# The modulated RMS norm redistributed between ScalarE and VectorE through the two `hf` buffers, with the semaphore declarations regrouped

A Trainium2 kernel in raw Bass, reviewed for correctness before it was run.

## The reference

~~~python
import math
import jax, jax.numpy as jnp
from jax import lax
import numpy as np
D_MODEL = 1024
BATCH = 1
SEQ = 128
DEPTH = 4
DEC_BATCH = 1
DEC_SEQ = 512
PAST_LEN = 256
GRID_W = 64
N_MIXERS = 3
N_POOL = (DEPTH + 2) // 3
N_HGRN = (DEPTH + 1) // 3
N_DIFF = DEPTH // 3
POOL_WINDOWS = (2, 4, 8, 16)
POOL_GROUP = D_MODEL // len(POOL_WINDOWS)
HGRN_EXPAND = 128
HGRN_HEADS = D_MODEL // HGRN_EXPAND
HGRN_DK = HGRN_EXPAND
HGRN_DV = D_MODEL // HGRN_HEADS
CHUNK = 32
DIFF_HEAD_DIM = 64
DIFF_HEADS = D_MODEL // (2 * DIFF_HEAD_DIM)
Q_BLOCK = 128
ROPE_BASE = 10000.0
D_FF = ((8 * D_MODEL // 3) + 127) // 128 * 128
CONV_W = 3
EPS = 1e-6
kernel_name = 'hybrid_diffusion_pool_hgrn2_diffattn_step'
F32 = jnp.float32
def rms_norm(x, g):
    xf = x.astype(F32)
    y = xf * lax.rsqrt(jnp.mean(xf * xf, axis=-1, keepdims=True) + EPS)
    return (y * g.astype(F32)).astype(x.dtype)
def modulation(cond, w, b, dtype):
    m = jax.nn.silu(cond.astype(F32)) @ w.astype(F32) + b.astype(F32)
    return [a[:, None, :].astype(dtype) for a in jnp.split(m, 6, axis=-1)]
def box_mean_1d(x, w, axis):
    n = x.shape[axis]
    cs = jnp.cumsum(x.astype(F32), axis=axis)
    cs = jnp.concatenate([jnp.zeros_like(lax.slice_in_dim(cs, 0, 1, axis=axis)), cs], axis=axis)
    t = jnp.arange(n)
    lo = jnp.clip(t - w // 2, 0, n)
    hi = jnp.clip(t + w // 2, 0, n)
    s = jnp.take(cs, hi, axis=axis) - jnp.take(cs, lo, axis=axis)
    shape = [1] * x.ndim
    shape[axis] = n
    return s / (hi - lo).astype(F32).reshape(shape)
def pool_mixer(h, rows, cols, w_pool, scale):
    bsz, n, _ = h.shape
    hg = h.reshape(bsz, rows, cols, len(POOL_WINDOWS), POOL_GROUP)
    outs = []
    for g, w in enumerate(POOL_WINDOWS):
        xg = hg[..., g, :]
        m = box_mean_1d(box_mean_1d(xg, w, 1), w, 2)
        outs.append(m - xg.astype(F32))
    d = jnp.stack(outs, axis=3)
    y = jnp.einsum('brwgi,gio->brwgo', d, w_pool.astype(F32))
    return (y.reshape(bsz, n, D_MODEL) * scale.astype(F32)).astype(h.dtype)
def conv_ffn(h, rows, cols, w_up, conv_w, conv_b, w_down):
    bsz, n, _ = h.shape
    u = (h @ w_up).reshape(bsz, rows, cols, 2 * D_FF)
    u = lax.conv_general_dilated(u, conv_w[:, :, None, :].astype(u.dtype), window_strides=(1, 1),
                                 padding='SAME', dimension_numbers=('NHWC', 'HWIO', 'NHWC'),
                                 feature_group_count=2 * D_FF) + conv_b
    a, v = jnp.split(u, 2, axis=-1)
    return (jax.nn.silu(a) * v).reshape(bsz, n, D_FF) @ w_down
def gla_scan(q, k, v, logf, s0):
    bsz, n, nh, _ = q.shape
    nc = n // CHUNK
    def chunks(a):
        return a.reshape(bsz, nc, CHUNK, nh, a.shape[-1]).transpose(1, 0, 3, 2, 4)
    lower = jnp.tril(jnp.ones((CHUNK, CHUNK), dtype=bool))[:, :, None]
    def step(state, inp):
        qc, kc, vc, fc = inp
        cum = jnp.cumsum(fc, axis=2)
        rel = cum[:, :, :, None, :] - cum[:, :, None, :, :]
        decay = jnp.exp(jnp.where(lower, rel, -jnp.inf))
        scores = jnp.einsum('bhtc,bhsc,bhtsc->bhts', qc, kc, decay)
        out = (jnp.einsum('bhts,bhsv->bhtv', scores, vc)
               + jnp.einsum('bhtc,bhcv->bhtv', qc * jnp.exp(cum), state))
        last = cum[:, :, -1:, :]
        state = (jnp.exp(last[:, :, 0, :])[..., None] * state
                 + jnp.einsum('bhsc,bhsv->bhcv', kc * jnp.exp(last - cum), vc))
        return state, out
    state, out = lax.scan(step, s0, (chunks(q), chunks(k), chunks(v), chunks(logf)))
    return out.transpose(1, 0, 3, 2, 4).reshape(bsz, n, nh, v.shape[-1]), state
def hgrn_mixer(h, w_in, lb_param, layer_idx, norm_g, w_out, s0):
    bsz, n, _ = h.shape
    q, iv, g, zf, zb = jnp.split((h @ w_in).astype(F32), 5, axis=-1)
    lbs = jax.nn.softmax(lb_param.astype(F32), axis=1)
    lbs = jnp.cumsum(lbs, axis=1) - lbs[:, :1]
    lb = lbs[:, layer_idx].reshape(2, HGRN_HEADS, HGRN_DK)
    def heads(a):
        return a.reshape(bsz, n, HGRN_HEADS, -1)
    q, iv, g = heads(q), heads(iv), heads(g)
    f_fw = lb[0] + (1.0 - lb[0]) * jax.nn.sigmoid(heads(zf))
    f_bw = lb[1] + (1.0 - lb[1]) * jax.nn.sigmoid(heads(zb))
    s0 = s0.astype(F32)
    o_fw, s_fw = gla_scan(q, 1.0 - f_fw, iv, jnp.log(f_fw), s0[:, 0])
    def rev(a):
        return a[:, ::-1]
    o_bw, s_bw = gla_scan(rev(q), rev(1.0 - f_bw), rev(iv), rev(jnp.log(f_bw)), s0[:, 1])
    o = rms_norm(o_fw + rev(o_bw), norm_g) * jax.nn.silu(g)
    y = o.reshape(bsz, n, D_MODEL) @ w_out.astype(F32)
    return y.astype(h.dtype), jnp.stack([s_fw, s_bw], axis=1)
def axial_rope(x):
    n = x.shape[1]
    t = jnp.arange(n)
    half = DIFF_HEAD_DIM // 2
    nf = half // 2
    inv = ROPE_BASE ** (-jnp.arange(nf, dtype=F32) / nf)
    def rot(xa, pos):
        ang = pos.astype(F32)[:, None] * inv
        cos = jnp.cos(ang)[None, :, None, None, :]
        sin = jnp.sin(ang)[None, :, None, None, :]
        x1, x2 = jnp.split(xa.astype(F32), 2, axis=-1)
        return jnp.concatenate([x1 * cos - x2 * sin, x2 * cos + x1 * sin], axis=-1)
    out = jnp.concatenate([rot(x[..., :half], t // GRID_W), rot(x[..., half:], t % GRID_W)], axis=-1)
    return out.astype(x.dtype)
def diff_attention(q, k, v, lam):
    bsz, nq = q.shape[:2]
    nb = nq // Q_BLOCK
    qb = q.astype(F32).reshape(bsz, nb, Q_BLOCK, DIFF_HEADS, 2, DIFF_HEAD_DIM).transpose(1, 0, 2, 3, 4, 5)
    kf, vf = k.astype(F32), v.astype(F32)
    scale = DIFF_HEAD_DIM ** -0.5
    def block(qi):
        p = jax.nn.softmax(jnp.einsum('bqhcd,bkhcd->bhcqk', qi, kf) * scale, axis=-1)
        w = p[:, :, 0] - lam * p[:, :, 1]
        return jnp.einsum('bhqk,bkhe->bqhe', w, vf)
    out = lax.map(block, qb)
    return out.transpose(1, 0, 2, 3, 4).reshape(bsz, nq, DIFF_HEADS, 2 * DIFF_HEAD_DIM)
def trunk_layer(x, cond, i, p, rows, cols, cache):
    sh1, sc1, gt1, sh2, sc2, gt2 = modulation(cond, p['ada_w'][i], p['ada_b'][i], x.dtype)
    h = rms_norm(x, p['norm1'][i]) * (1 + sc1) + sh1
    kind, j = i % N_MIXERS, i // N_MIXERS
    produced = None
    bsz, n, _ = x.shape
    if kind == 0:
        y = pool_mixer(h, rows, cols, p['pool_w'][j], p['pool_scale'][j])
    elif kind == 1:
        if cache is None:
            s0 = jnp.zeros((bsz, 2, HGRN_HEADS, HGRN_DK, HGRN_DV), F32)
        else:
            s0 = cache['state_hgrn'][:, j]
        y, produced = hgrn_mixer(h, p['hgrn_w_in'][j], p['hgrn_lb'], i, p['hgrn_norm'][j],
                                 p['hgrn_w_out'][j], s0)
    else:
        q, k, v = jnp.split(h @ p['diff_w_in'][j], 3, axis=-1)
        q = q.reshape(bsz, n, DIFF_HEADS, 2, DIFF_HEAD_DIM)
        k = k.reshape(bsz, n, DIFF_HEADS, 2, DIFF_HEAD_DIM)
        v = v.reshape(bsz, n, DIFF_HEADS, 2 * DIFF_HEAD_DIM)
        if cache is None:
            produced = (k, v)
        else:
            q, k = axial_rope(q), axial_rope(k)
            k = jnp.concatenate([cache['cache_k'][:, j].astype(k.dtype), k], axis=1)
            v = jnp.concatenate([cache['cache_v'][:, j].astype(v.dtype), v], axis=1)
        lam_init = 0.8 - 0.6 * math.exp(-0.3 * i)
        lp = p['diff_lambda'][j].astype(F32)
        lam = jnp.exp(jnp.sum(lp[0] * lp[1])) - jnp.exp(jnp.sum(lp[2] * lp[3])) + lam_init
        o = diff_attention(q, k, v, lam)
        o = rms_norm(o, p['diff_subln'][j]) * (1.0 - lam_init)
        y = o.reshape(bsz, n, D_MODEL) @ p['diff_w_out'][j].astype(F32)
    x = x + gt1 * y.astype(x.dtype)
    h = rms_norm(x, p['norm2'][i]) * (1 + sc2) + sh2
    f = conv_ffn(h, rows, cols, p['ffn_w_up'][i], p['ffn_conv_w'][i], p['ffn_conv_b'][i], p['ffn_w_down'][i])
    x = x + gt2 * f.astype(x.dtype)
    return x, produced
def setup_inputs(seed: int = 0) -> dict:
    key = jax.random.key(seed)
    ks = jax.random.split(key, 32)
    nrm = jax.random.normal
    d = D_MODEL
    return {
        'x_prompt': nrm(ks[0], (BATCH, SEQ, d), F32),
        'x_sample': nrm(ks[1], (DEC_BATCH, DEC_SEQ, d), F32),
        'state_hgrn': nrm(ks[2], (DEC_BATCH, N_HGRN, 2, HGRN_HEADS, HGRN_DK, HGRN_DV), F32),
        'cache_k': nrm(ks[3], (DEC_BATCH, N_DIFF, PAST_LEN, DIFF_HEADS, 2, DIFF_HEAD_DIM), F32),
        'cache_v': nrm(ks[4], (DEC_BATCH, N_DIFF, PAST_LEN, DIFF_HEADS, 2 * DIFF_HEAD_DIM), F32),
        'c': nrm(ks[5], (DEC_BATCH, d), F32),
        'c_ctx': nrm(ks[6], (d,), F32),
        'ada_w': nrm(ks[7], (DEPTH, d, 6 * d), F32) * (0.5 * d ** -0.5),
        'ada_b': nrm(ks[8], (DEPTH, 6 * d), F32) * 0.01,
        'norm1': 1.0 + 0.02 * nrm(ks[9], (DEPTH, d), F32),
        'norm2': 1.0 + 0.02 * nrm(ks[10], (DEPTH, d), F32),
        'final_norm': 1.0 + 0.02 * nrm(ks[11], (d,), F32),
        'pool_w': nrm(ks[12], (N_POOL, len(POOL_WINDOWS), POOL_GROUP, POOL_GROUP), F32) * POOL_GROUP ** -0.5,
        'pool_scale': 1.0 + 0.02 * nrm(ks[13], (N_POOL, d), F32),
        'hgrn_w_in': nrm(ks[14], (N_HGRN, d, 5 * d), F32) * d ** -0.5,
        'hgrn_lb': nrm(ks[15], (2, DEPTH, d), F32) * 0.5,
        'hgrn_norm': 1.0 + 0.02 * nrm(ks[16], (N_HGRN, HGRN_DV), F32),
        'hgrn_w_out': nrm(ks[17], (N_HGRN, d, d), F32) * d ** -0.5,
        'diff_w_in': nrm(ks[18], (N_DIFF, d, 3 * d), F32) * d ** -0.5,
        'diff_lambda': nrm(ks[19], (N_DIFF, 4, DIFF_HEAD_DIM), F32) * 0.1,
        'diff_subln': 1.0 + 0.02 * nrm(ks[20], (N_DIFF, 2 * DIFF_HEAD_DIM), F32),
        'diff_w_out': nrm(ks[21], (N_DIFF, d, d), F32) * d ** -0.5,
        'ffn_w_up': nrm(ks[22], (DEPTH, d, 2 * D_FF), F32) * d ** -0.5,
        'ffn_conv_w': nrm(ks[23], (DEPTH, CONV_W, CONV_W, 2 * D_FF), F32) * (1.0 / CONV_W),
        'ffn_conv_b': nrm(ks[24], (DEPTH, 2 * D_FF), F32) * 0.01,
        'ffn_w_down': nrm(ks[25], (DEPTH, D_FF, d), F32) * D_FF ** -0.5,
    }
def reference(x_prompt, x_sample, state_hgrn, cache_k, cache_v, c, c_ctx, ada_w, ada_b, norm1, norm2,
              final_norm, pool_w, pool_scale, hgrn_w_in, hgrn_lb, hgrn_norm, hgrn_w_out, diff_w_in,
              diff_lambda, diff_subln, diff_w_out, ffn_w_up, ffn_conv_w, ffn_conv_b, ffn_w_down):
    p = dict(ada_w=ada_w, ada_b=ada_b, norm1=norm1, norm2=norm2, pool_w=pool_w, pool_scale=pool_scale,
             hgrn_w_in=hgrn_w_in, hgrn_lb=hgrn_lb, hgrn_norm=hgrn_norm, hgrn_w_out=hgrn_w_out,
             diff_w_in=diff_w_in, diff_lambda=diff_lambda, diff_subln=diff_subln, diff_w_out=diff_w_out,
             ffn_w_up=ffn_w_up, ffn_conv_w=ffn_conv_w, ffn_conv_b=ffn_conv_b, ffn_w_down=ffn_w_down)
    cache = dict(state_hgrn=state_hgrn, cache_k=cache_k, cache_v=cache_v)
    ctx_cond = c_ctx[None, :]
    rows = x_sample.shape[1] // GRID_W
    xp, xs = x_prompt, x_sample
    states, keys, vals = [], [], []
    for i in range(DEPTH):
        xp, produced = trunk_layer(xp, ctx_cond, i, p, 1, xp.shape[1], None)
        if i % N_MIXERS == 1:
            states.append(produced)
        elif i % N_MIXERS == 2:
            keys.append(produced[0])
            vals.append(produced[1])
        xs, _ = trunk_layer(xs, c, i, p, rows, GRID_W, cache)
    y_prompt = rms_norm(xp, final_norm)
    y_sample = rms_norm(xs, final_norm)
    new_state_hgrn = jnp.stack(states, axis=1)
    new_cache_k = jnp.stack(keys, axis=1)
    new_cache_v = jnp.stack(vals, axis=1)
    return (y_prompt, y_sample, new_state_hgrn, new_cache_k, new_cache_v)
_drawn_inputs = setup_inputs
def setup_inputs(seed=0):
    import zlib
    import numpy as np
    out = dict(_drawn_inputs(seed))
    spreads = {}
    factors = {'state_hgrn': 3.899,
     'norm2': 5.27,
     'final_norm': 7.848,
     'pool_scale': 6.048,
     'hgrn_norm': 33.468,
     'diff_lambda': 4.461,
     'diff_subln': 63.87,
     'ffn_conv_b': 8.0}
    for name, (base, spread) in spreads.items():
        noise = np.random.default_rng([zlib.crc32(name.encode()), seed]).standard_normal(out[name].shape)
        drawn = base * np.exp(spread * noise) if base else spread * noise
        out[name] = __import__('jax').numpy.asarray(drawn.astype(out[name].dtype))
    for name, factor in factors.items():
        out[name] = (out[name] * factor).astype(out[name].dtype)
    return out
~~~

## The kernel before

This version passed the check below.

Parts that the change does not touch are left out, as marked.

~~~python
from contextlib import ExitStack
import math
import concourse.bass as bass
from concourse import mybir
F32 = mybir.dt.float32
F32R = mybir.dt.float32r
U32 = mybir.dt.uint32
ACT = mybir.ActivationFunctionType
ALU = mybir.AluOpType
AX = mybir.AxisListType
P = 128
D_MODEL = 1024
KT = D_MODEL // P
N_SAMPLE, N_PROMPT = 512, 128
T = N_SAMPLE + N_PROMPT
GRID_W = 64
ROWS = N_SAMPLE // GRID_W
DEPTH = 4
D_FF = ((8 * D_MODEL // 3) + 127) // 128 * 128
NPAIR = D_FF // P
HEADS = 8
LEVELS = 7
PAST = 256
EPS = 1e-6
KINDS = [i % 3 for i in range(DEPTH)]
CHUNKS_MOD = 48
RING_G = 10
SEGMENTS = [("up", 0, 10), ("down", 0, 8), ("up", 10, 8), ("down", 8, 4), ("up", 18, 2), ("up", 20, 2),
            ("down", 12, 6), ("down", 18, 4)]
RANGES = [(0, N_SAMPLE, 0), (N_SAMPLE, T, 1)]
BANK = 512
OUT = BANK - T // 2
HALVES = [(0, T // 2), (T // 2, T)]
SLOTS = 4
SCALE = 64 ** -0.5
MOD_AT = OUT + T
LATE_AT = (MOD_AT, 0)
EARLY = CHUNKS_MOD // 3
POOL_WINDOWS = (2, 4, 8, 16)
# ... lines 40 to 75 left out
PLAN = tile_plan()
NTILES = len(PLAN)
NJOBS = sum(what != "mod" for what, *_ in PLAN)
def trunk(nc, dram):
    ctx = ExitStack()
    with ctx:
        def sb(name, shape, dt=F32):
            return ctx.enter_context(nc.sbuf_tensor(name, shape, dt))
        def sem(name):
            return ctx.enter_context(nc.semaphore(name))
# ... lines 86 to 111 left out
        U = T
# ... lines 113 to 135 left out
        pool_w = pool("pool_w", 4 * 2 * 256)
        box_m = pool("box_m", U)
        sg = pool("sg", KT * 2)
        pool_h = nc.alloc_sbuf_tensor_at("pool_h", [P, KT, T], F32, offset=h_base)
        pool_d = nc.alloc_sbuf_tensor_at("pool_d", [P, KT, T], F32, offset=h_base + KT * unit)
        hg = Region("hgrn")
        hg.at = kept
        q, f_f, f_b, v_t, v_tok, gate0, gate1 = [hg(n, U) for n in ("q", "f_f", "f_b", "v_t", "v_tok", "gate0", "gate1")]
        gates = [gate0, gate1]
        qf, qb, kf, kb, tot_f, tot_b = [hg(n, U) for n in ("qf", "qb", "kf", "kb", "tot_f", "tot_b")]
        k_sum, scores = hf
        masks = hg("masks", 8 * P)
        states = hg("states", 8 * P)
        st_out = hg("st_out", 2 * P)
        lb_in = hg("lb_in", 2 * DEPTH * KT)
        lb = hg("lb", 4 * KT)
        df = Region("diff")
        df.at = kept
        dq, dk, dv_t, dv_tok = [df(n, U) for n in ("q", "k", "v_t", "v_tok")]
        cos, sin = df("cos", N_SAMPLE), df("sin", N_SAMPLE)
        turn = df("turn", P)
        kc, vc = [[df(f"{n}{j}", PAST) for j in range(2)] for n in ("kc", "vc")]
        qr, kr = df("qr", U), df("kr", U)
        NK = N_SAMPLE + PAST
        prob = [df("prob0", NK), df("prob1", NK)]
        prob_t = df("prob_t", NK)
        o_sb = hf[0]
        lam_in = df("lam_in", 4 * 64)
        acc = [ctx.enter_context(nc.psum_tensor(f"acc{j}", [P, 1024], F32)) for j in range(SLOTS)]
        result = [a[:, OUT:OUT + T] for a in acc]
        cond_landed, bias_landed = sem("cond_landed"), sem("bias_landed")
        loaded = sem("loaded")
        raw_landed = [sem(f"raw_landed{j}") for j in range(SLOTS)]
        hi_done, lo_done, job_done, job_used = sem("hi_done"), sem("lo_done"), sem("job_done"), sem("job_used")
        dve_step, act_step = sem("dve_step"), sem("act_step")
        sq_done, sq_used = sem("sq_done"), sem("sq_used")
        sqrt_done, rstd_done = sem("sqrt_done"), sem("rstd_done")
        scaled, h_full, h_ready = sem("scaled"), sem("h_full"), sem("h_ready")
        x_ready = sem("x_ready")
        silu_cond_done = sem("silu_cond_done")
        mod_ready, mod_a_ready = sem("mod_ready"), sem("mod_a_ready")
        conv_landed = sem("conv_landed")
        center_done, silu_done, gated, g_rounded, g_ready = [
            sem(n) for n in ("center_done", "silu_done", "gated", "g_rounded", "g_ready")]
        mixer_landed = sem("mixer_landed")
        sig_done, v_turned, v_ready, level_ready, level_done, masked = [
            sem(n) for n in ("sig_done", "v_turned", "v_ready", "level_ready", "level_done", "masked")]
        kt_turned, kt_ready, ds_done, states_ready, o_done, st_ready, st_stored, s0_landed = [
            sem(n) for n in ("kt_turned", "kt_ready", "ds_done", "states_ready", "o_done", "st_ready", "st_stored", "s0_landed")]
        osq_done, o_moved, oms_done, osqrt_done, o_full, o_rounded, o_ready = [
            sem(n) for n in ("osq_done", "o_moved", "oms_done", "osqrt_done", "o_full", "o_rounded", "o_ready")]
        pool_ready, pool_done = sem("pool_ready"), sem("pool_done")
        cache_landed = [sem("cache_landed0"), sem("cache_landed1")]
        rot_done, qk_ready, sc_done, mx_ready, exp_done, w_ready, wt_done, wt_ready, kv_stored, lam_sem = [
            sem(n) for n in ("rot_done", "qk_ready", "sc_done", "mx_ready", "exp_done", "w_ready",
                             "wt_done", "wt_ready", "kv_stored", "lam_sem")]
        pv_done, o_copied = sem("pv_done"), sem("o_copied")
        lb_sem = sem("lb_sem")
        y_ready, y_stored = sem("y_ready"), sem("y_stored")
        first, first_t, n = {}, {}, 0
        for t, (what, layer, index, nk) in enumerate(PLAN):
            if what != "mod":
                first.setdefault((what, layer), n)
                first_t.setdefault((what, layer), t)
                n += 1
        for layer in range(DEPTH):
            first_t["up", layer] -= layer + 1 < DEPTH
        POOL_LAYERS = [layer for layer in range(DEPTH) if KINDS[layer] == 0]
        pools = {layer: i for i, layer in enumerate(POOL_LAYERS)}
        mixer_loads, at = {}, 0
        for layer in range(DEPTH):
            at += 16 * (3, 2, 4)[KINDS[layer]]
            mixer_loads[layer] = at
        plain_norms = {2 * layer for layer in POOL_LAYERS}
        split_norms = [sum(1 for m in range(k) if m not in plain_norms) for k in range(2 * DEPTH + 2)]
        N_CONST = 6
        def x_updates(k):
            if k % 2 and KINDS[k // 2] == 0:
                return x_ready, KT * pools[k // 2]
            if k % 2:
                return job_used, first[("hgrn_out" if KINDS[k // 2] == 1 else "diff_out", k // 2)]
            layer = k // 2
            return job_used, first[("up", layer - 1)] + 2 * NPAIR + KT * (sum(what == "down" for what, *_ in SEGMENTS) - 1)
        def late_mods(layer):
            return first_t["up", layer] - CHUNKS_MOD // 2
        wall, out_y = dram["wall"], dram["y"]
        def segments(layer):
            n, t, k = first["up", layer], first_t["up", layer], (layer + 1) * CHUNKS_MOD
            for what, p0, count in SEGMENTS:
                mods = has_mods(layer, what, p0, count)
                yield what, p0, count, n, t, mods, k
                jobs = 2 * count if what == "up" else KT
# ... lines 228 to 238 left out
        def _(sp):
# ... lines 240 to 243 left out
            for dst, src in ((x[:], dram["x"]), (norms[:], dram["norms"]), (ones_d[:], dram["ones_d"]),
                             (ones_h[:], dram["ones_h"]), (ident[:], dram["ident"]), (norms_h[:], dram["norms_h"])):
                sp.dma_start(dst, src).then_inc(loaded, 16)
            with sp.Fori(0, NTILES // SLOTS - 1) as i:
                for j in range(SLOTS):
                    sp.wait_ge(lo_done, i * SLOTS + (j + 1))
                    sp.dma_start(w_raw[j][:], wall[i * SLOTS + (SLOTS + j)]).then_inc(raw_landed[j], 16)
            for kt in range(KT):
                sp.wait_ge(y_ready, kt + 1)
                sp.dma_start(out_y[:, kt], pool_h[:, kt, :]).then_inc(y_stored, 16)
            sp.wait_ge(y_stored, 16 * KT)
        @block.gpsimd
        def _(pl):
            with pl.Fori(0, NTILES // SLOTS) as i:
                for j in range(SLOTS):
                    pl.wait_ge(hi_done, i * SLOTS + (j + 1))
                    nc.gpsimd.tensor_tensor(w_lo[j][:], w_raw[j][:], w_hi[j][:].bitcast(F32),
                                            ALU.subtract).then_inc(lo_done, 1)
        @block.tensor
        def _(pe):
# ... lines 264 to 267 left out
            def job(n, t, ps, j, nk, hi, lo, h_at=None):
# ... lines 269 to 271 left out
                for c0, c1 in HALVES:
                    for k in range(nk):
                        if h_at is not None and c0 == 0:
                            pe.wait_ge(h_ready, h_at + k + 1)
                        wk = slice(k * P, (k + 1) * P)
                        terms = [(w_hi[j][:, wk], hi(k)[:, c0:c1]), (w_hi[j][:, wk], lo(k)[:, c0:c1]),
# ... lines 278 to 282 left out
            def job_steps(n0, t0, a, b, depth, h_at=None):
                for step in range(a, b):
# ... lines 285 to 289 left out
                    if h_at is not None and step < KT:
                        pe.wait_ge(h_ready, h_at + k + 1)
                    wk = slice(k * P, (k + 1) * P)
                    for c0, c1 in HALVES:
# ... lines 294 to 303 left out
            def mod_tiles(i):
                for c in range(SLOTS):
                    if not (isinstance(i, int) and i == 0):
                        pe.wait_ge(mod_ready, i * SLOTS + (c - SLOTS + 1))
                    mod_tile(i * SLOTS + c, c, c)
            def norm(k, n_used):
                if n_used:
                    pe.wait_ge(job_used, n_used)
                for kt in range(KT):
                    pe.wait_ge(sq_done, KT * k + kt + 1)
                    for c0, c1 in HALVES:
                        mm = nc.tensor.matmul(result[0][:, c0:c1], ones_d[:], sq[kt % 2][:, c0:c1],
                                              start=(kt == 0), stop=(kt == KT - 1))
                    mm.then_inc(sq_used, 1)
            def head_norm(h0, ps):
                pe.wait_ge(osq_done, h0 + 1)
                for c0, c1, _ in RANGES:
                    mm = nc.tensor.matmul(ps[:, c0:c1], ones_h[:], sq[0][:, c0:c1], start=True, stop=True)
                mm.then_inc(oms_done, 1)
            def tokens(dst, src, tiles):
                for c in range(tiles):
                    mm = nc.tensor.transpose(dst[:, c * P:(c + 1) * P], src[:, c * P:(c + 1) * P], ident[:])
# ... lines 326 to 333 left out
            for layer, kind in enumerate(KINDS):
# ... lines 335 to 421 left out
                else:
# ... lines 423 to 426 left out
                    def scores_of(tile, kcache):
                        at = slice(tile * P, (tile + 1) * P)
                        for c in range(2):
# ... lines 430 to 433 left out
                            else:
                                mm = nc.tensor.matmul(acc[1 + c][:, 0:P], qr[rows, at], kr[rows, at], start=True, stop=True)
                        mm.then_inc(sc_done, 1)
                    for h in range(HEADS):
                        pe.wait_ge(job_used, n0 + 3 * h + 3)
                        if h:
                            pe.wait_ge(exp_done, 2 * qt)
                        tokens(acc[2], dv_t, 5).then_inc(v_turned, 1)
                        nc.tensor.matmul(acc[1][:, 0:512], turn[:], dq[:, 0:512], start=True, stop=True)
                        nc.tensor.matmul(acc[1][:, 512:1024], turn[:], dk[:, 0:512], start=True, stop=True).then_inc(rot_done, 1)
                        if h:
                            pe.wait_ge(o_copied, qt)
                            head_norm(hd, acc[3])
                            hd += 1
                        pe.wait_ge(qk_ready, h + 1)
                        pe.wait_ge(v_ready, HEADS + h + 1)
                        pe.wait_ge(cache_landed[h % 2], 32 * (h // 2 + 1))
                        kcache, vcache = kc[h % 2], vc[h % 2]
                        scores_of(0, kcache)
                        for tile in range(5):
                            if tile < 4:
                                pe.wait_ge(exp_done, 2 * qt + 2)
                                scores_of(tile + 1, kcache)
                            pe.wait_ge(w_ready, qt + 1)
                            if qt:
                                pe.wait_ge(o_copied, qt)
                            if tile == 0 and h:
                                pe.wait_ge(osqrt_done, hd)
                            nkt = 6 if tile < 4 else 1
                            tokens(acc[3], prob[0], nkt).then_inc(wt_done, 1)
                            if h + 1 < HEADS:
                                job_steps(n0 + 3 * (h + 1), t0 + 3 * (h + 1), 5 * tile, min(5 * tile + 5, 3 * KT), 1)
                            pe.wait_ge(wt_ready, qt + 1)
                            terms = []
                            for k in range(nkt):
# ... lines 469 to 474 left out
                                terms.append((vals, prob_t[:, k * P:(k + 1) * P]))
                            product(acc[3][:, 768:896], terms).then_inc(pv_done, 1)
                            qt += 1
                    pe.wait_ge(o_copied, qt)
                    head_norm(hd, acc[3])
                    hd += 1
# ... lines 481 to 486 left out
                for what, p0, count, n, t, mods, k in segments(layer):
                    def body(i, what=what, p0=p0, count=count, n=n, t=t, mods=mods, begins=False):
                        per = 1 + mods
                        for j in range(SLOTS):
                            tile = i * (SLOTS * per) + (t + per * j)
                            if mods:
                                if begins and j == 0:
                                    pe.wait_ge(sqrt_done, 2 * layer + 2)
                                if not (isinstance(i, int) and n == 0):
                                    pe.wait_ge(job_used, i * SLOTS + (n + j - (SLOTS - 1)))
# ... lines 497 to 518 left out
        def _(act):
            steps = [0]
            def link(ins):
                ins.then_inc(act_step, 1)
                steps[0] += 1
                act.wait_ge(act_step, steps[0])
            def high(t, j):
                act.wait_ge(raw_landed[j], (t - j) * 4 + 16)
                if not (isinstance(t, int) and t < SLOTS):
                    act.wait_ge(job_done, t - (SLOTS - 1))
                nc.scalar.activation(w_hi[j][:], w_raw[j][:], ACT.Copy).then_inc(hi_done, 1)
            def ahead(t, j):
                if isinstance(t, int) and t + 3 >= NTILES:
                    return
                high(t + 3, (j + 3) % SLOTS)
            def ahead4(i, t):
                for j in range(SLOTS):
                    ahead(i * SLOTS + (t + j), j)
            def mixer_constants(layer):
                what = {0: ((inv, dram["inv"]), (pool_w, dram["pool_w"][pools.get(layer, 0)]),
                            (sg, dram["pool_scale"][pools.get(layer, 0)])),
                        1: ((masks, dram["masks"]), (lb_in, dram["lb"])),
                        2: ((cos, dram["cos"]), (sin, dram["sin"]), (turn, dram["turn"]), (lam_in, dram["lam"]))}[KINDS[layer]]
                for dst, src in what:
                    act.dma_start(dst[:], src).then_inc(mixer_landed, 16)
            def norm(k, plain):
                for kt in range(KT):
                    if k:
                        updated, before = x_updates(k)
                        if kt == 0:
                            act.wait_ge(h_full, KT * k)
                            if split_norms[k]:
                                act.wait_ge(h_ready, KT * split_norms[k])
                            nc.scalar.activation(warm[:, k:k + 1], ones_d[:, 0:1], ACT.Sqrt)
                        act.wait_ge(updated, before + kt + 1)
                    if KT * k + kt >= 2:
                        act.wait_ge(sq_used, KT * k + kt - 1)
                    nc.scalar.activation(sq[kt % 2][:], x[:, kt, :], ACT.Square).then_inc(sq_done, 1)
                act.wait_ge(sq_used, KT * (k + 1))
                if k % 2 == 0 and k < 2 * DEPTH:
                    mixer_constants(k // 2)
                nc.scalar.activation(rstd[:], result[0], ACT.Sqrt, bias=EPS).then_inc(sqrt_done, 1)
                if k == 2 * DEPTH:
                    return
                layer, c0_b = k // 2, 24 * (k % 2)
                for kt in range(KT):
                    act.wait_ge(scaled, KT * k + kt + 1)
                    dst = pool_h[:, kt, :] if plain else h_hi[:, kt, :]
                    for c0, c1, row in RANGES:
                        b = 2 * (c0_b + kt) + row
                        ins = nc.scalar.activation(dst[:, c0:c1], sq[kt % 2][:, c0:c1], ACT.Identity,
                                                   bias=mod[:, layer % 2, b:b + 1])
                    ins.then_inc(h_full, 1)
                    if k == 0 and kt < SLOTS:
                        ahead(EARLY + kt, kt)
            def head_norm(h0, src, ps, last, moved=False):
                act.wait_ge(*last)
                if h0:
                    act.wait_ge(o_ready, h0)
                nc.scalar.activation(sq[0][:], src[:, 0:T], ACT.Square).then_inc(osq_done, 1)
                if moved:
                    nc.scalar.activation(sq[1][:], src[:, 0:T], ACT.Copy).then_inc(o_moved, 1)
                act.wait_ge(oms_done, h0 + 1)
                nc.scalar.activation(rstd[:], ps[:, 0:T], ACT.Sqrt, bias=EPS).then_inc(osqrt_done, 1)
            def high_o(h0, h):
                act.wait_ge(o_full, h0 + 1)
                nc.scalar.activation(g_hi[:, h, :], sq[1][:], ACT.Copy).then_inc(o_rounded, 1)
            act.wait_ge(cond_landed, 16)
            nc.scalar.activation(sq[0][:, 0:2 * KT], sil_cond[:], ACT.Sigmoid).then_inc(act_step, 1)
            for j in range(3):
                high(j, j)
            act.wait_ge(silu_cond_done, 1)
            nc.scalar.activation(cond[:, :, 0:2], sil_cond[:].rearrange("p (k r) -> p k r", r=2), ACT.Copy).then_inc(act_step, 1)
            ahead4(0, 0)
            with act.Fori(1, EARLY // SLOTS) as i:
                ahead4(i, 0)
            act.wait_ge(loaded, 16 * N_CONST)
            hd = 0
            for layer, kind in enumerate(KINDS):
                norm(2 * layer, kind == 0)
                if kind == 0:
                    if layer == 0:
                        ahead4(0, EARLY + SLOTS)
                    with act.Fori(0, CHUNKS_MOD // 8) as i:
                        ahead4(i, late_mods(layer))
                if kind == 1:
                    n0, t0 = first[("hgrn_in", layer)], first_t[("hgrn_in", layer)]
                    act.wait_ge(lb_sem, 1)
                    nc.scalar.activation(lb_in[:], lb_in[:], ACT.Exp).then_inc(lb_sem, 1)
                    def project_head(h):
                        for part in range(5):
                            n, t = n0 + 5 * h + part, t0 + 5 * h + part
                            ahead(t, t % SLOTS)
                            if part in (1, 2, 4):
                                act.wait_ge(job_done, t + 1)
                                dst = {1: f_f, 2: f_b, 4: gates[h % 2]}[part]
                                if part == 1 and h:
                                    act.wait_ge(level_ready, (h - 1) * (LEVELS + 2) + 3)
                                nc.scalar.activation(dst[:], result[n % 2], ACT.Sigmoid).then_inc(sig_done, 1)
                    project_head(0)
                    for h in range(HEADS):
                        act.dma_start(states[:, 0:P], dram["s0"][0, h]).then_inc(s0_landed, 16)
                        act.dma_start(states[:, 7 * P:8 * P], dram["s0"][1, h]).then_inc(s0_landed, 16)
                        if h + 1 < HEADS:
                            project_head(h + 1)
                        act.wait_ge(st_ready, h + 1)
                        act.dma_start(dram["new_state"][h], st_out[:]).then_inc(st_stored, 16)
                        head_norm(hd, acc[3], acc[2], (o_done, h + 1), moved=True)
                        high_o(hd, h)
# ... lines 628 to 631 left out
                elif kind == 2:
                    act.wait_ge(lam_sem, 1)
                    nc.scalar.activation(small[:, 2:4], small[:, 0:2], ACT.Exp).then_inc(lam_sem, 1)
                    n0, t0 = first[("diff_in", layer)], first_t[("diff_in", layer)]
                    qt = 0
                    for h in range(2):
                        act.dma_start(kc[h][:], dram["cache_k"][h]).then_inc(cache_landed[h], 16)
                        act.dma_start(vc[h][:], dram["cache_v"][h]).then_inc(cache_landed[h], 16)
                    for part in range(3):
                        ahead(t0 + part, (t0 + part) % SLOTS)
                    for h in range(HEADS):
                        act.wait_ge(v_ready, HEADS + h + 1)
                        act.wait_ge(qk_ready, h + 1)
                        act.dma_start(dram["new_k"][h], kr[:, N_SAMPLE:T]).then_inc(kv_stored, 16)
                        act.dma_start(dram["new_v"][h], dv_tok[:, N_SAMPLE:T]).then_inc(kv_stored, 16)
                        def exps(tile):
                            nk = NK if tile < 4 else P
                            act.wait_ge(mx_ready, 5 * h + tile + 1)
                            for c in range(2):
                                nc.scalar.activation(prob[c][:, 0:nk], acc[1 + c][:, 0:nk], ACT.Exp,
                                                     bias=small[:, 10 + c:11 + c], scale=SCALE,
                                                     accum_out=small[:, 12 + c:13 + c]).then_inc(exp_done, 1)
                        if h:
                            high_o(hd, h - 1)
                            hd += 1
                        exps(0)
                        for tile in range(5):
                            nk = NK if tile < 4 else P
                            if h + 1 < HEADS and tile % 2 == 0:
                                t = t0 + 3 * (h + 1) + tile // 2
                                ahead(t, t % SLOTS)
                            act.wait_ge(wt_done, qt + 1)
                            nc.scalar.activation(prob_t[:, 0:nk], acc[3][:, 0:nk], ACT.Copy).then_inc(wt_ready, 1)
                            if tile < 4:
                                exps(tile + 1)
                            qt += 1
                        head_norm(hd, o_sb, acc[3], (o_copied, qt))
                        if h + 2 < HEADS:
                            act.dma_start(kc[h % 2][:], dram["cache_k"][h + 2]).then_inc(cache_landed[h % 2], 16)
                            act.dma_start(vc[h % 2][:], dram["cache_v"][h + 2]).then_inc(cache_landed[h % 2], 16)
                    high_o(hd, HEADS - 1)
                    hd += 1
# ... lines 674 to 676 left out
                norm(2 * layer + 1, False)
                act.dma_start(conv[:], dram["conv"][layer]).then_inc(conv_landed, 16)
                act.wait_ge(conv_landed, 16 * (layer + 1))
                g_at = NPAIR * layer
                for what, p0, count, n, t, mods, k in segments(layer):
                    per = 1 + mods
                    if what == "up":
                        def finish(d, side, slot):
# ... lines 685 to 687 left out
                            act.wait_ge(gated, d + 1)
                            nc.scalar.activation(g_hi[:, slot, :], sil[side][:], ACT.Copy).then_inc(g_rounded, 1)
                        def body(i, fresh, n=n, t=t, p0=p0, per=per):
                            for pair in range(2):
                                p = i * 2 + (p0 + pair)
                                done = i * 2 + (g_at + p0 + pair)
                                for side in range(2):
# ... lines 695 to 703 left out
                                    nc.scalar.activation(dst[:], result[j], ACT.Identity,
                                                         bias=conv[:, bass.ds(c10 + 9, 1)],
                                                         scale=conv[:, bass.ds(c10 + 4, 1)]).then_inc(center_done, 1)
                                if pair or not fresh:
                                    act.wait_ge(job_used, i * SLOTS + (n + 2 * pair - 1))
# ... lines 709 to 729 left out
            norm(2 * DEPTH, True)
            act.wait_ge(st_stored, 16 * HEADS)
            act.wait_ge(kv_stored, 32 * HEADS)
        @block.vector
        def _(dve):
            V = nc.vector
            steps = [0]
            def link(ins):
                ins.then_inc(dve_step, 1)
                steps[0] = steps[0] + 1
                dve.wait_ge(dve_step, steps[0])
            def linked_loop(iters, per, body, start=0):
                base = steps[0]
                if iters - start == 1:
                    body(start)
                    assert steps[0] == base + per
                    return
                with dve.Fori(start, iters) as i:
                    steps[0] = i * per + (base - start * per)
                    body(i)
                steps[0] = base + per * (iters - start)
            def mod_tile(k, ps, layer, at=MOD_AT):
                c = (k - layer * CHUNKS_MOD) * 2
                out = mod[:, layer % 2, bass.ds(c, 2)]
                link(V.tensor_tensor(out, acc[ps][:, at:at + 2], mod_b[:, layer, bass.ds(c, 2)], ALU.add))
                V.tensor_tensor(out, acc[ps][:, at + 2:at + 4], out, ALU.add).then_inc(mod_ready, 1)
            def norm(k, plain):
                layer = k // 2
                if k < 2 * DEPTH:
                    dve.wait_ge(mod_ready, (layer + 1) * CHUNKS_MOD - (CHUNKS_MOD // 2 if plain else 0) if k else EARLY)
                    s0 = 2 * (24 * (k % 2) + 8)
                    V.scalar_tensor_tensor(out=mod_a[:], in0=mod[:, layer % 2, s0:s0 + 2 * KT], scalar=1.0,
                                           in1=norms[:, k, :], op0=ALU.add, op1=ALU.mult).then_inc(mod_a_ready, 1)
                    dve.wait_ge(mod_a_ready, k + 1)
                dve.wait_ge(sqrt_done, k + 1)
                V.reciprocal(rstd[:], rstd[:]).then_inc(rstd_done, 1)
                dve.wait_ge(rstd_done, k + 1)
                for kt in range(KT):
                    if k == 2 * DEPTH:
                        V.scalar_tensor_tensor(out=pool_h[:, kt, :], in0=x[:, kt, :], scalar=norms[:, k, 2 * kt:2 * kt + 1],
                                               in1=rstd[:], op0=ALU.mult, op1=ALU.mult).then_inc(y_ready, 1)
                        continue
                    if kt >= 2 and plain:
                        dve.wait_ge(h_full, KT * k + kt - 1)
                    elif kt >= 2:
                        dve.wait_ge(h_ready, KT * split_norms[k] + kt - 1)
                    for c0, c1, row in RANGES:
                        ins = V.scalar_tensor_tensor(out=sq[kt % 2][:, c0:c1], in0=x[:, kt, c0:c1],
                                                     scalar=mod_a[:, 2 * kt + row:2 * kt + row + 1],
                                                     in1=rstd[:, c0:c1], op0=ALU.mult, op1=ALU.mult)
                    ins.then_inc(scaled, 1)
                    if not plain and kt >= 1:
                        low_h(k, kt - 1)
                if k < 2 * DEPTH and not plain:
                    low_h(k, KT - 1)
            def low_h(k, kt):
                dve.wait_ge(h_full, KT * k + kt + 1)
                layer, c0_b = k // 2, 24 * (k % 2)
                for c0, c1, row in RANGES:
                    b = 2 * (c0_b + kt) + row
                    ins = V.scalar_tensor_tensor(out=h_lo[:, kt, c0:c1], in0=sq[kt % 2][:, c0:c1],
                                                 scalar=mod[:, layer % 2, b:b + 1], in1=h_hi[:, kt, c0:c1].bitcast(F32),
                                                 op0=ALU.add, op1=ALU.subtract)
                ins.then_inc(h_ready, 1)
            def add_x(o, src, scalars, at):
                for c0, c1, row in RANGES:
                    ins = V.scalar_tensor_tensor(out=x[:, o, c0:c1], in0=src[:, c0:c1],
                                                 scalar=scalars[:, bass.ds(at + row, 1)],
                                                 in1=x[:, o, c0:c1], op0=ALU.mult, op1=ALU.add)
                return ins
            def project(n, t, layer):
                for o in range(KT):
                    dve.wait_ge(job_done, t + o + 1)
                    add_x(o, result[(n + o) % SLOTS], mod[:, layer % 2, :], 2 * (16 + o)).then_inc(job_used, 1)
            def head_norm(h0, src, gain, gated_by):
                dve.wait_ge(osqrt_done, h0 + 1)
                link(V.reciprocal(rstd[:], rstd[:]))
                link(V.tensor_tensor(sq[1][:], src[:, 0:T], rstd[:], ALU.mult))
                if gated_by is not None:
                    V.scalar_tensor_tensor(out=sq[1][:], in0=sq[1][:], scalar=gain, in1=gated_by[:],
                                           op0=ALU.mult, op1=ALU.mult).then_inc(o_full, 1)
                else:
                    V.tensor_scalar(sq[1][:], sq[1][:], gain, None, ALU.mult).then_inc(o_full, 1)
            def low_o(h0, h):
                dve.wait_ge(o_rounded, h0 + 1)
                V.tensor_tensor(g_lo[:, h, :], sq[1][:], g_hi[:, h, :].bitcast(F32), ALU.subtract).then_inc(o_ready, 1)
            def lower_bounds(layer):
                v = lb_in[:].rearrange("p (d l k) -> p d l k", d=2, l=DEPTH)
                by_layer = [v[:, :, l, :] for l in range(DEPTH)]
                top = lb[:, 0:2 * KT].rearrange("p (d k) -> p d k", d=2)
                rest = lb[:, 2 * KT:4 * KT].rearrange("p (d k) -> p d k", d=2)
                link(V.tensor_tensor(top, by_layer[0], by_layer[1], ALU.max))
                for l in range(2, DEPTH):
                    link(V.tensor_tensor(top, top, by_layer[l], ALU.max))
                for l in range(DEPTH):
                    ins = V.tensor_tensor(by_layer[l], by_layer[l], top, ALU.subtract)
                ins.then_inc(lb_sem, 1)
                dve.wait_ge(lb_sem, 2)
                link(V.tensor_tensor(rest, by_layer[0], by_layer[1], ALU.add))
                for l in range(2, DEPTH):
# ... lines 830 to 836 left out
            dve.wait_ge(act_step, 1)
            V.tensor_tensor(sil_cond[:], sil_cond[:], sq[0][:, 0:2 * KT], ALU.mult).then_inc(silu_cond_done, 1)
            dve.wait_ge(act_step, 2)
            V.tensor_tensor(cond[:, :, 2:4], sil_cond[:].rearrange("p (k r) -> p k r", r=2), cond[:, :, 0:2].bitcast(F32),
                            ALU.subtract).then_inc(silu_cond_done, 1)
            def mod_tiles(i):
                for c in range(SLOTS):
# ... lines 844 to 849 left out
            for layer, kind in enumerate(KINDS):
                norm(2 * layer, kind == 0)
                if kind == 0:
                    if layer == 0:
                        mod_tiles(EARLY // SLOTS)
                    dve.wait_ge(mixer_landed, mixer_loads[layer])
                    for b in box_v:
                        link(V.memset(b[:], 0.0))
                    for kt in range(KT):
                        g = kt // 2
                        w = POOL_WINDOWS[g]
                        dve.wait_ge(h_full, KT * 2 * layer + kt + 1)
                        H = [b[:].rearrange("p (r c) -> p r c", c=80) for b in box_h]
                        B = [b[:].rearrange("p (r c) -> p r c", c=GRID_W) for b in box_v]
# ... lines 864 to 906 left out
                        link(V.tensor_tensor(box_m[:, N_SAMPLE:T], box_h[1][:, a + lo_c:a + hi_c],
                                             inv[:, g * T + N_SAMPLE:(g + 1) * T], ALU.mult))
                        V.tensor_tensor(pool_d[:, kt, :], box_m[:], pool_h[:, kt, :], ALU.subtract).then_inc(pool_ready, 1)
                        if layer == 0 and kt == 0:
                            mod_tiles(EARLY // SLOTS + 1)
# ... lines 912 to 918 left out
                        for u in {3: (0, 1), 5: (2, 3), 7: (4, 5, 6, 7)}.get(kt, ()):
                            dve.wait_ge(pool_done, KT * pools[layer] + u + 1)
                            add_x(u, result[1 + u % 3], sg, 2 * u).then_inc(x_ready, 1)
                elif kind == 1:
                    n0, t0 = first[("hgrn_in", layer)], first_t[("hgrn_in", layer)]
# ... lines 924 to 1182 left out
def kernel(**inputs):
# ... lines 1184 to 1265 left out
    dram = {k: nc.dram_tensor(f"in_{k}", v.shape, F32, kind="ExternalInput").ap() for k, v in data.items()}
    dram |= {k: nc.dram_tensor(f"out_{k}", v, F32, kind="ExternalOutput").ap() for k, v in outs.items()}
# ... lines 1268 to 1275 left out
~~~

## The change

The norm now does one plain multiply on VectorE, `x * rstd`, over the whole width. ScalarE applies the modulation scale and shift in a single `Identity` activation, into one of two fp32 buffers `hf[kt % 2]`. ScalarE then rounds that buffer into `h_hi` with a `Copy`, signalled by the new semaphore `h_rounded`, and VectorE forms `h_lo` by one subtraction. This replaces the two-range `scalar_tensor_tensor` pairs on VectorE. The semaphore declarations are also regrouped, with DMA semaphores first and the rest by stage.

~~~diff
--- before.py
+++ after.py
@@ -165,34 +165,31 @@
         result = [a[:, OUT:OUT + T] for a in acc]
         cond_landed, bias_landed = sem("cond_landed"), sem("bias_landed")
         loaded = sem("loaded")
         raw_landed = [sem(f"raw_landed{j}") for j in range(SLOTS)]
+        conv_landed, mixer_landed = sem("conv_landed"), sem("mixer_landed")
+        s0_landed = sem("s0_landed")
+        cache_landed = [sem("cache_landed0"), sem("cache_landed1")]
+        st_stored, kv_stored, y_stored = sem("st_stored"), sem("kv_stored"), sem("y_stored")
         hi_done, lo_done, job_done, job_used = sem("hi_done"), sem("lo_done"), sem("job_done"), sem("job_used")
         dve_step, act_step = sem("dve_step"), sem("act_step")
-        sq_done, sq_used = sem("sq_done"), sem("sq_used")
-        sqrt_done, rstd_done = sem("sqrt_done"), sem("rstd_done")
-        scaled, h_full, h_ready = sem("scaled"), sem("h_full"), sem("h_ready")
-        x_ready = sem("x_ready")
-        silu_cond_done = sem("silu_cond_done")
-        mod_ready, mod_a_ready = sem("mod_ready"), sem("mod_a_ready")
-        conv_landed = sem("conv_landed")
+        sq_done, sq_used, sqrt_done, rstd_done = sem("sq_done"), sem("sq_used"), sem("sqrt_done"), sem("rstd_done")
+        scaled, h_full, h_rounded, h_ready = sem("scaled"), sem("h_full"), sem("h_rounded"), sem("h_ready")
+        y_ready = sem("y_ready")
+        silu_cond_done, mod_ready, mod_a_ready = sem("silu_cond_done"), sem("mod_ready"), sem("mod_a_ready")
+        pool_ready, pool_done, x_ready = sem("pool_ready"), sem("pool_done"), sem("x_ready")
         center_done, silu_done, gated, g_rounded, g_ready = [
             sem(n) for n in ("center_done", "silu_done", "gated", "g_rounded", "g_ready")]
-        mixer_landed = sem("mixer_landed")
-        sig_done, v_turned, v_ready, level_ready, level_done, masked = [
-            sem(n) for n in ("sig_done", "v_turned", "v_ready", "level_ready", "level_done", "masked")]
-        kt_turned, kt_ready, ds_done, states_ready, o_done, st_ready, st_stored, s0_landed = [
-            sem(n) for n in ("kt_turned", "kt_ready", "ds_done", "states_ready", "o_done", "st_ready", "st_stored", "s0_landed")]
+        lb_sem, sig_done, v_turned, v_ready = sem("lb_sem"), sem("sig_done"), sem("v_turned"), sem("v_ready")
+        level_ready, level_done, masked = sem("level_ready"), sem("level_done"), sem("masked")
+        kt_turned, kt_ready, ds_done, states_ready, o_done, st_ready = [
+            sem(n) for n in ("kt_turned", "kt_ready", "ds_done", "states_ready", "o_done", "st_ready")]
         osq_done, o_moved, oms_done, osqrt_done, o_full, o_rounded, o_ready = [
             sem(n) for n in ("osq_done", "o_moved", "oms_done", "osqrt_done", "o_full", "o_rounded", "o_ready")]
-        pool_ready, pool_done = sem("pool_ready"), sem("pool_done")
-        cache_landed = [sem("cache_landed0"), sem("cache_landed1")]
-        rot_done, qk_ready, sc_done, mx_ready, exp_done, w_ready, wt_done, wt_ready, kv_stored, lam_sem = [
-            sem(n) for n in ("rot_done", "qk_ready", "sc_done", "mx_ready", "exp_done", "w_ready",
-                             "wt_done", "wt_ready", "kv_stored", "lam_sem")]
-        pv_done, o_copied = sem("pv_done"), sem("o_copied")
-        lb_sem = sem("lb_sem")
-        y_ready, y_stored = sem("y_ready"), sem("y_stored")
+        lam_sem, rot_done, qk_ready, sc_done, mx_ready, exp_done = [
+            sem(n) for n in ("lam_sem", "rot_done", "qk_ready", "sc_done", "mx_ready", "exp_done")]
+        w_ready, wt_done, wt_ready, pv_done, o_copied = [
+            sem(n) for n in ("w_ready", "wt_done", "wt_ready", "pv_done", "o_copied")]
         first, first_t, n = {}, {}, 0
         for t, (what, layer, index, nk) in enumerate(PLAN):
             if what != "mod":
                 first.setdefault((what, layer), n)
@@ -562,14 +559,20 @@
                     return
                 layer, c0_b = k // 2, 24 * (k % 2)
                 for kt in range(KT):
                     act.wait_ge(scaled, KT * k + kt + 1)
-                    dst = pool_h[:, kt, :] if plain else h_hi[:, kt, :]
+                    dst = pool_h[:, kt, :] if plain else hf[kt % 2][:]
+                    if not plain and kt >= 2:
+                        act.wait_ge(h_ready, KT * split_norms[k] + kt - 1)
                     for c0, c1, row in RANGES:
                         b = 2 * (c0_b + kt) + row
                         ins = nc.scalar.activation(dst[:, c0:c1], sq[kt % 2][:, c0:c1], ACT.Identity,
+                                                   scale=mod_a[:, 2 * kt + row:2 * kt + row + 1],
                                                    bias=mod[:, layer % 2, b:b + 1])
                     ins.then_inc(h_full, 1)
+                    if not plain:
+                        act.wait_ge(h_full, KT * k + kt + 1)
+                        nc.scalar.activation(h_hi[:, kt, :], dst, ACT.Copy).then_inc(h_rounded, 1)
                     if k == 0 and kt < SLOTS:
                         ahead(EARLY + kt, kt)
             def head_norm(h0, src, ps, last, moved=False):
                 act.wait_ge(*last)
@@ -768,30 +771,18 @@
                     if k == 2 * DEPTH:
                         V.scalar_tensor_tensor(out=pool_h[:, kt, :], in0=x[:, kt, :], scalar=norms[:, k, 2 * kt:2 * kt + 1],
                                                in1=rstd[:], op0=ALU.mult, op1=ALU.mult).then_inc(y_ready, 1)
                         continue
-                    if kt >= 2 and plain:
+                    if kt >= 2:
                         dve.wait_ge(h_full, KT * k + kt - 1)
-                    elif kt >= 2:
-                        dve.wait_ge(h_ready, KT * split_norms[k] + kt - 1)
-                    for c0, c1, row in RANGES:
-                        ins = V.scalar_tensor_tensor(out=sq[kt % 2][:, c0:c1], in0=x[:, kt, c0:c1],
-                                                     scalar=mod_a[:, 2 * kt + row:2 * kt + row + 1],
-                                                     in1=rstd[:, c0:c1], op0=ALU.mult, op1=ALU.mult)
-                    ins.then_inc(scaled, 1)
+                    V.tensor_tensor(sq[kt % 2][:], x[:, kt, :], rstd[:], ALU.mult).then_inc(scaled, 1)
                     if not plain and kt >= 1:
                         low_h(k, kt - 1)
                 if k < 2 * DEPTH and not plain:
                     low_h(k, KT - 1)
             def low_h(k, kt):
-                dve.wait_ge(h_full, KT * k + kt + 1)
-                layer, c0_b = k // 2, 24 * (k % 2)
-                for c0, c1, row in RANGES:
-                    b = 2 * (c0_b + kt) + row
-                    ins = V.scalar_tensor_tensor(out=h_lo[:, kt, c0:c1], in0=sq[kt % 2][:, c0:c1],
-                                                 scalar=mod[:, layer % 2, b:b + 1], in1=h_hi[:, kt, c0:c1].bitcast(F32),
-                                                 op0=ALU.add, op1=ALU.subtract)
-                ins.then_inc(h_ready, 1)
+                dve.wait_ge(h_rounded, KT * split_norms[k] + kt + 1)
+                V.tensor_tensor(h_lo[:, kt, :], hf[kt % 2][:], h_hi[:, kt, :].bitcast(F32), ALU.subtract).then_inc(h_ready, 1)
             def add_x(o, src, scalars, at):
                 for c0, c1, row in RANGES:
                     ins = V.scalar_tensor_tensor(out=x[:, o, c0:c1], in0=src[:, c0:c1],
                                                  scalar=scalars[:, bass.ds(at + row, 1)],
~~~

## The check

The check is the build for the chip, then a run in the instruction-level simulator with its race detector on. The run must end, and the outputs must be finite and agree with the reference within bounds. The ways it can end:

A. it passes
B. a data race: two accesses to the same memory (SBUF, PSUM or DRAM) that nothing orders, a PSUM bank conflict among them
C. a semaphore race: a wait that different increments can meet, or an increment or clear that is not ordered with a wait and can change what the wait sees
D. deadlock or hang: instructions wait on each other for ever, whether the build finds the cycle, the simulator stops, or the run times out
E. NaN or inf turns up in an output or on the way
F. wrong values: finite, but they differ from the reference by more than the check allows
G. a read of memory that was never written or still holds another tile's data, or an access out of bounds
H. the build refuses the kernel: no space, an operand or instruction that the hardware rules do not allow, or a check of the builder such as low-precision accumulation
I. the chip stops the program with an error

## The review, before the run

**`hf` as a new norm buffer (most risk).** ScalarE writes it, ScalarE reads it in the `Copy`, and VectorE reads it in `low_h`.
- Write to `Copy`: `act.wait_ge(h_full, KT * k + kt + 1)` stands between them, so the same-engine read-after-write is covered.
- Write to `low_h`: VectorE waits for `h_rounded` at `KT * split_norms[k] + kt + 1`, which is later still.
- Reuse at kt >= 2: `act.wait_ge(h_ready, KT * split_norms[k] + kt - 1)` is the count after `low_h(kt-2)`, the last reader of that slot.
- Reuse at kt 0 and 1: the norm opens with `h_ready >= KT * split_norms[k]`, so the previous split norm has been read out.

**`hf` shared with the mixers** (`k_sum, scores = hf`, `o_sb = hf[0]`).
- Before the mixer: its work follows matmul jobs that need all eight `h_ready` steps.
- After the mixer: the first `hf` write follows `scaled`, which follows `sqrt_done`. That needs all eight squares, and each square waits on `x_updates`. All output projections have then been consumed, so no matmul still reads `scores` or `k_sum`.
- Both halves of `hf` are live beside the hgrn region, and `hf[0]` beside the diff region. Constants loaded in `mixer_constants` should therefore not lie under them. The allocation is in lines not shown.

**`mod_a`, now read by ScalarE.**
- Read-after-write: VectorE waits for `mod_a_ready` before any `scaled` increment, and ScalarE waits for `scaled`.
- Overwrite by the next norm: in a split norm VectorE has passed `low_h(KT - 1)`, hence the last `h_rounded`. In a plain norm the pool loop waits `h_full` up to `KT * 2 * layer + 8`. Every ScalarE read is over by then.

**`sq`.** `low_h` no longer reads it, so ScalarE is the only reader. `dve.wait_ge(h_full, KT * k + kt - 1)` is the count after step kt-2, which is right for two slots. Later writers (squares, head norms) follow `h_full` or a chain through `h_ready`.

**Counts.**
- `h_full` gains 8 per norm for k = 0..7, plain norms included, so `KT * k` is the right base.
- `h_rounded` and `h_ready` gain 8 per split norm only. Plain norms are 0 and 6, so `split_norms[7]` is 5 and norm 7 waits from 41 to 48. Both reach 48.
- Each of these semaphores has one incrementing engine.

**Deadlock.** VectorE runs s0, s1, low0, s2, low1, and so on. ScalarE at kt=2 needs `scaled` 3 and `h_ready` 1. low0 comes before s2 and needs only `h_rounded` 1. VectorE's s2 needs `h_full` 1. No cycle appears, and in a split norm nothing inside this loop waits on TensorE.

**`h_hi` and `h_lo`.** TensorE still waits for `h_ready`, which now follows `h_rounded`. Overwrite protection through `x_updates` is unchanged. The final norm writes `pool_h` from VectorE, and ScalarE returns before touching `hf`.

**Operand rules.** `Identity` with per-partition `scale` and `bias` is already used for the convolution centre. `Copy` from an fp32 buffer into an fp32r tile is already used for `g_hi`. `hf` should be 640 wide, since `o_sb` is read as `src[:, 0:T]` and `U = T`. Both inputs of `low_h` start at partition 0.

**Numerics.** `(x * rstd) * a + b` only reorders the multiplications. The Trainium skill's "ScalarE: Activation LUTs" gives the affine as one fp32 fused multiply-add. The low part is subtracted from the very value that was rounded.

**Declarations.** Every old semaphore name reappears once and `h_rounded` is new. About 72 are used, far under the 256 the Trainium skill's overview page states.

**Least trust:** the unseen allocation of `hf`. If it overlaid something live during a norm, such as the `conv` tile loaded right after the second norm, a race would follow.

Chances: A 90, B 4, C 1, D 1, E 0.5, F 2, G 0.5, H 1, I 0.
Forecast: A

## The result

The version passed the check.

## Which parts matter

Each of these was run through the same check:

- the change without its part at lines 772 to 780 (from `if kt >= 2 and plain:`) of the kernel before: gave wrong values ("output 0 (1, 128, 1024): relative error 1.328e+00 (under 2e-2 is asked for); farthest at (0, 60, 370): 2.3626577854156494 for -68.95917510986328 / output 1 (1, 512, 1024): relative error 1.183e+00 (under 2e-2 is asked for); farthest at (0, 5, 432): -18.971881866455078 for 54.65205383300781 / output 2 (1, 1, 2, 8, 128, 128): relative error 9.772e-01 (under 2e-2 is asked for); farthest at (0, 0, 1, 4, 6, 13): -1.0891618728637695 for 2.3166332244873047")
- the change without its part at lines 786 to 793 (from `dve.wait_ge(h_full, KT * k + kt + 1)`) of the kernel before: failed with a data race ("RaceCondition: Single-core race (core 0) / WRITE(ffn_sq0_50) without proper synchronization with prior op READ(ffn_sq0_50) which is DVE instruction #251, but this WRITE is only synchronized with DVE instructions through #249. / Prior Instruction I-20345 : DVE TensorScalarPtr wait:S[h_full]>=9 out=[dt.float32r@h_lo_set:[[5120, 128], [1, 512]]] in=[dt.float32@ffn_sq0_50_set:[[640, 128], [1, 512]], dt.float32@mod_set+48:[[192, 128], [1, 1]], dt.float32@h_hi_set:[[5120, 128], [1, 512]]] op0=AluOpType.add reverse0=False op1=AluOpType.subtract reverse1=False a")

## Why

The change moves the `mod_a` scale from VectorE to ScalarE, and it moves the source of `h_lo` from `sq` to `hf`. Each move has parts on both engines. The two left-out runs show that neither of the two VectorE parts can be left out alone.

**Scale applied once.** VectorE now computes only `V.tensor_tensor(sq[kt % 2][:], x[:, kt, :], rstd[:], ALU.mult)`, and ScalarE applies `scale=mod_a[...]` with the bias. With the old VectorE lines 772 to 780 kept, both engines scale, giving `x * rstd * a * a + b`. That run gave wrong values, with relative errors of 1.328, 1.183 and 0.9772 on outputs 0, 1 and 2. No race was reported, so only the comparison with the reference caught it.

**Reuse of `sq`.** VectorE's guard at `kt >= 2` is now `dve.wait_ge(h_full, KT * k + kt - 1)`. It shows that ScalarE has finished reading the slot and says nothing about VectorE's own readers. It suffices because the new `low_h` reads `hf` and `h_hi`, not `sq`.

The run with the old `low_h` decides this. Its message names a read of `ffn_sq0_50` with `wait:S[h_full]>=9`. Since 9 = 8·1 + 0 + 1, this is norm 1, tile 0, and the 512-column output makes it the first range. In code order VectorE issues tile 0's multiply, tile 1's multiply, the two `low_h` ranges of tile 0, then tile 2's multiply into `sq[0]`. That last multiply waits for `h_full` 9, which proves ScalarE's read of tile 0 done and, of VectorE's own instructions, those through tile 0's multiply. The numbers fit: read #251, synchronised through #249. The cut message does not name the writer; the tile-2 multiply follows from this count. Even without the race, old `low_h` would have used an unscaled `sq`.

**The two `hf` slots.**
- `act.wait_ge(h_full, KT * k + kt + 1)` orders the `Identity` write before the `Copy` that reads it.
- `dve.wait_ge(h_rounded, KT * split_norms[k] + kt + 1)` orders both before the subtraction.
- `act.wait_ge(h_ready, KT * split_norms[k] + kt - 1)` holds the write of tile kt until `low_h(kt - 2)` is done. It looks redundant: the wait on `scaled` just before it needs tile kt's multiply, which VectorE issues after `low_h(kt - 2)`, and the range pairs already rely on an increment covering earlier instructions of its engine. Its removal was not run.

**Counter base.** `h_full` rises in all eight modulated norms, so its base is `KT * k`. `h_rounded` and `h_ready` rise only in the six split norms, so their base is `KT * split_norms[k]`. With `KT * k` in the `h_rounded` wait, `low_h(0)` of norm 1 would ask for 9. ScalarE would give 1 and 2, then stop at tile 2 on `scaled` 11, whose multiply VectorE issues after that `low_h(0)`. This would be a hang, not run.

**`mod_a`.** Its reader is now ScalarE and its writer is VectorE. The next write follows `h_rounded` for tile 7 in a split norm. In a plain norm it follows the pool loop's `dve.wait_ge(h_full, KT * 2 * layer + kt + 1)` at kt = 7.

**Low part.** `h_lo` is `hf - h_hi`, taken from the same fp32 value that was rounded.

**Not settled.** The individual ScalarE waits were not removed one by one, and the semaphore regrouping was not undone (not run). The placement of `hf` is in lines left out. The pass shows no reported race over it, without showing the reason.

## On a chip

The pass leaves open whether the ScalarE `Copy` into the fp32r tile rounds on silicon as it does in the simulator, and whether the new split is faster; nothing shown measures either. The waits between dependent instructions of one engine matter on a chip too: the Trainium skill's "VectorE: DVE Perf Modes" reports stale same-engine reads measured on trn2 where no semaphore stands between producer and consumer.

## The review in hindsight

The forecast of A was right. The step that decided it is the `sq` paragraph: "`low_h` no longer reads it", so the `h_full` count "is right for two slots". The run with the old `low_h` confirms exactly this dependence, since the same wait became a race once `low_h` read `sq` again.

The count bases were also worked out with numbers (`split_norms[7]` is 5, waits from 41 to 48), and this, with the Deadlock paragraph, answers the hang suspicion for this loop. The numerics paragraph holds, though it did not spell out that the scale must be absent from VectorE for its formula to be true; the other run shows the cost of having it on both engines.

There is a small flaw. "ScalarE is the only reader" of `sq` is too wide, because TensorE reads the squares from `sq` in its own `norm`. The code covers this: VectorE waits for `sqrt_done`, which follows `act.wait_ge(sq_used, KT * (k + 1))`.

The place named as least trusted, the allocation of `hf`, rests on lines left out. Naming it as open was fair.

## What to carry to other kernels

When a wait is weakened from "the last stage is done" to "the middle stage is done", list every remaining reader of the buffer, including readers on the waiting engine itself. The run with the old `low_h` raced because `h_full` did not cover VectorE's own earlier read. When a factor moves from one engine to another, check that it appears exactly once along the path, because the doubled scale gave finite wrong values and only the comparison caught it.
